# Projection weight tile prefetch: four tiles loaded in the modulation block, splits moved to later chunks, input tables merged, refill loop shifted by one pair

A Trainium2 kernel in raw Bass, reviewed for correctness before it was run.

## The reference

~~~python
import jax
import jax.numpy as jnp
from jax import lax
import numpy as np
D_MODEL = 1024
BATCH = 1
SEQ = 1024
DEPTH = 1
MIX_WIDTH = D_MODEL
GLA_WIDTH = MIX_WIDTH // 2
POOL_WIDTH = MIX_WIDTH - GLA_WIDTH
GLA_HEADS = 4
GLA_DV = GLA_WIDTH // GLA_HEADS
GLA_DK = GLA_DV // 2
GLA_KEY_WIDTH = GLA_HEADS * GLA_DK
GLA_GATE_RANK = 16
GLA_TAU = 16.0
GLA_CHUNK = 64
POOL_WINDOWS = (2, 4, 8, 16)
POOL_GROUPS = len(POOL_WINDOWS)
POOL_GROUP_WIDTH = POOL_WIDTH // POOL_GROUPS
PEER_HEADS = 8
PEER_NKEYS = 128
PEER_EXPERTS = PEER_NKEYS * PEER_NKEYS
PEER_QDIM = 256
PEER_HALF = PEER_QDIM // 2
PEER_TOPK = 16
PEER_TOKEN_BLOCK = 128
N_MOD = 6
EPS = 1e-6
IN_SIZES = (GLA_KEY_WIDTH, GLA_KEY_WIDTH, GLA_WIDTH, GLA_WIDTH, GLA_GATE_RANK, GLA_GATE_RANK, POOL_WIDTH)
IN_COLS = sum(IN_SIZES)
IN_SPLITS = tuple(int(s) for s in np.cumsum(IN_SIZES)[:-1])
kernel_name = "hybrid_gla_pool_peer_encoder_layer"
def rmsnorm(x, g):
    xf = x.astype(jnp.float32)
    y = xf * lax.rsqrt(jnp.mean(xf * xf, axis=-1, keepdims=True) + EPS)
    return (y * g.astype(jnp.float32)).astype(x.dtype)
def gla_chunked(q, k, v, log_a, strict):
    B, H, S, dk = q.shape
    dv = v.shape[-1]
    C = GLA_CHUNK
    n = S // C
    qc = q.reshape(B, H, n, C, dk).astype(jnp.float32)
    kc = k.reshape(B, H, n, C, dk).astype(jnp.float32)
    vc = v.reshape(B, H, n, C, dv).astype(jnp.float32)
    b = jnp.cumsum(log_a.reshape(B, H, n, C, dk), axis=3)
    b_last = b[:, :, :, -1:, :]
    q_dec = qc * jnp.exp(b)
    k_inv = kc * jnp.exp(-b)
    k_end = kc * jnp.exp(b_last - b)
    scores = jnp.einsum('bhnid,bhnjd->bhnij', q_dec, k_inv)
    mask = jnp.tril(jnp.ones((C, C), dtype=bool), k=-1 if strict else 0)
    scores = jnp.where(mask, scores, 0.0)
    o_intra = jnp.einsum('bhnij,bhnjv->bhniv', scores, vc)
    u = jnp.einsum('bhnjd,bhnjv->bhndv', k_end, vc)
    gamma = jnp.exp(b_last[:, :, :, 0, :])
    def step(state, inp):
        g_n, u_n = inp
        return g_n[..., None] * state + u_n, state
    init = jnp.zeros((B, H, dk, dv), jnp.float32)
    _, s_prev = lax.scan(step, init, (jnp.moveaxis(gamma, 2, 0), jnp.moveaxis(u, 2, 0)))
    s_prev = jnp.moveaxis(s_prev, 0, 2)
    o_inter = jnp.einsum('bhnid,bhndv->bhniv', q_dec, s_prev)
    return (o_intra + o_inter).reshape(B, H, S, dv)
def gla_group(q, k, v, r, af, ab, w_af, b_af, w_ab, b_ab, g_head):
    B, S, _ = q.shape
    def heads(t, d):
        return t.reshape(B, S, GLA_HEADS, d).transpose(0, 2, 1, 3)
    qh = heads(q, GLA_DK) * (GLA_DK ** -0.5)
    kh = heads(k, GLA_DK)
    vh = heads(v, GLA_DV)
    log_af = jax.nn.log_sigmoid((af @ w_af + b_af).astype(jnp.float32)) / GLA_TAU
    log_ab = jax.nn.log_sigmoid((ab @ w_ab + b_ab).astype(jnp.float32)) / GLA_TAU
    o_f = gla_chunked(qh, kh, vh, heads(log_af, GLA_DK), strict=False)
    o_b = jnp.flip(gla_chunked(jnp.flip(qh, 2), jnp.flip(kh, 2), jnp.flip(vh, 2),
                               jnp.flip(heads(log_ab, GLA_DK), 2), strict=True), 2)
    o = jnp.transpose(o_f + o_b, (0, 2, 1, 3)).astype(q.dtype)
    o = rmsnorm(o, g_head.reshape(GLA_HEADS, GLA_DV)).reshape(B, S, GLA_WIDTH)
    return o * jax.nn.silu(r)
def pool_group(p, w_pool, pool_scale):
    B, S, W = p.shape
    pf = p.astype(jnp.float32)
    cs = jnp.concatenate([jnp.zeros((B, 1, W), jnp.float32), jnp.cumsum(pf, axis=1)], axis=1)
    pos = jnp.arange(S)
    outs = []
    for gi, w in enumerate(POOL_WINDOWS):
        sl = slice(gi * POOL_GROUP_WIDTH, (gi + 1) * POOL_GROUP_WIDTH)
        lo = jnp.clip(pos - w // 2, 0, S)
        hi = jnp.clip(pos + w // 2, 0, S)
        seg = cs[:, :, sl]
        total = seg[:, hi] - seg[:, lo]
        count = (hi - lo).astype(jnp.float32)[None, :, None]
        outs.append(total / count - pf[:, :, sl])
    pooled = jnp.stack(outs, axis=2).astype(p.dtype)
    y = jnp.einsum('bsgc,gcd->bsgd', pooled, w_pool)
    return y.reshape(B, S, POOL_WIDTH) * pool_scale
def peer_ffn(h, w_q, sub_keys, u_tab, v_tab):
    B, S, D = h.shape
    T = B * S
    K = PEER_TOPK
    ht = h.reshape(T, D)
    q = (ht @ w_q).reshape(T, PEER_HEADS, 2, PEER_HALF)
    s = jnp.einsum('thpd,hpnd->thpn', q, sub_keys).astype(jnp.float32)
    vals, idx = lax.top_k(s, K)
    cand = vals[:, :, 0, :, None] + vals[:, :, 1, None, :]
    top_s, top_pos = lax.top_k(cand.reshape(T, PEER_HEADS, K * K), K)
    i1 = jnp.take_along_axis(idx[:, :, 0], top_pos // K, axis=-1)
    i2 = jnp.take_along_axis(idx[:, :, 1], top_pos % K, axis=-1)
    experts = (i1 * PEER_NKEYS + i2).reshape(T, PEER_HEADS * K)
    gates = jax.nn.softmax(top_s, axis=-1).reshape(T, PEER_HEADS * K)
    nb = T // PEER_TOKEN_BLOCK
    def block(args):
        xb, eb, gb = args
        a = jax.nn.gelu(jnp.einsum('td,ted->te', xb, u_tab[eb]), approximate=False)
        coeff = (gb * a.astype(jnp.float32)).astype(xb.dtype)
        return jnp.einsum('te,ted->td', coeff, v_tab[eb])
    y = lax.map(block, (ht.reshape(nb, PEER_TOKEN_BLOCK, D),
                        experts.reshape(nb, PEER_TOKEN_BLOCK, PEER_HEADS * K),
                        gates.reshape(nb, PEER_TOKEN_BLOCK, PEER_HEADS * K)))
    return y.reshape(B, S, D)
def setup_inputs(seed: int = 0) -> dict:
    key = jax.random.key(seed)
    ks = jax.random.split(key, 24)
    L, D = DEPTH, D_MODEL
    f32 = jnp.float32
    def nrm(k, shape, scale):
        return jax.random.normal(k, shape, f32) * scale
    def gain(k, shape):
        return 1.0 + 0.01 * jax.random.normal(k, shape, f32)
    return {
        "x": jax.random.normal(ks[0], (BATCH, SEQ, D), f32),
        "c": jax.random.normal(ks[1], (BATCH, D), f32),
        "w_mod": nrm(ks[2], (L, D, N_MOD * D), 0.5 * D ** -0.5),
        "b_mod": nrm(ks[3], (L, N_MOD * D), 0.01),
        "g_pre_mix": gain(ks[4], (L, D)),
        "g_post_mix": gain(ks[5], (L, D)),
        "w_in": nrm(ks[6], (L, D, IN_COLS), D ** -0.5),
        "w_alpha_f": nrm(ks[7], (L, GLA_GATE_RANK, GLA_KEY_WIDTH), GLA_GATE_RANK ** -0.5),
        "b_alpha_f": nrm(ks[8], (L, GLA_KEY_WIDTH), 0.01),
        "w_alpha_b": nrm(ks[9], (L, GLA_GATE_RANK, GLA_KEY_WIDTH), GLA_GATE_RANK ** -0.5),
        "b_alpha_b": nrm(ks[10], (L, GLA_KEY_WIDTH), 0.01),
        "g_gla_head": gain(ks[11], (L, GLA_WIDTH)),
        "w_pool": nrm(ks[12], (L, POOL_GROUPS, POOL_GROUP_WIDTH, POOL_GROUP_WIDTH), POOL_GROUP_WIDTH ** -0.5),
        "pool_scale": gain(ks[13], (L, POOL_WIDTH)),
        "w_out": nrm(ks[14], (L, MIX_WIDTH, D), MIX_WIDTH ** -0.5),
        "g_pre_ffn": gain(ks[15], (L, D)),
        "g_post_ffn": gain(ks[16], (L, D)),
        "w_peer_q": nrm(ks[17], (L, D, PEER_HEADS * PEER_QDIM), D ** -0.5),
        "peer_sub_keys": nrm(ks[18], (L, PEER_HEADS, 2, PEER_NKEYS, PEER_HALF), PEER_HALF ** -0.5),
        "peer_u": nrm(ks[19], (L, PEER_EXPERTS, D), D ** -0.5),
        "peer_v": nrm(ks[20], (L, PEER_EXPERTS, D), PEER_HEADS ** -0.5),
    }
def reference(x, c, w_mod, b_mod, g_pre_mix, g_post_mix, w_in, w_alpha_f, b_alpha_f, w_alpha_b, b_alpha_b,
              g_gla_head, w_pool, pool_scale, w_out, g_pre_ffn, g_post_ffn, w_peer_q, peer_sub_keys,
              peer_u, peer_v):
    cond = jax.nn.silu(c)
    for l in range(DEPTH):
        mod = cond @ w_mod[l] + b_mod[l]
        sh1, sc1, gt1, sh2, sc2, gt2 = [m[:, None, :] for m in jnp.split(mod, N_MOD, axis=-1)]
        h = rmsnorm(x, g_pre_mix[l]) * (1 + sc1) + sh1
        z = h @ w_in[l]
        q, k, v, r, af, ab, p = jnp.split(z, IN_SPLITS, axis=-1)
        o_gla = gla_group(q, k, v, r, af, ab, w_alpha_f[l], b_alpha_f[l], w_alpha_b[l], b_alpha_b[l],
                          g_gla_head[l])
        o_pool = pool_group(p, w_pool[l], pool_scale[l])
        mix = jnp.concatenate([o_gla.astype(x.dtype), o_pool.astype(x.dtype)], axis=-1) @ w_out[l]
        x = x + gt1 * rmsnorm(mix, g_post_mix[l])
        h2 = rmsnorm(x, g_pre_ffn[l]) * (1 + sc2) + sh2
        y = peer_ffn(h2, w_peer_q[l], peer_sub_keys[l], peer_u[l], peer_v[l])
        x = x + gt2 * rmsnorm(y, g_post_ffn[l])
    return x
_drawn_inputs = setup_inputs
def setup_inputs(seed=0):
    import zlib
    import numpy as np
    out = dict(_drawn_inputs(seed))
    spreads = {}
    factors = {'g_pre_mix': 2.835,
     'g_post_mix': 3.119,
     'b_alpha_f': 7.443,
     'b_alpha_b': 6.528,
     'g_gla_head': 4.303,
     'pool_scale': 3.539,
     'g_post_ffn': 8.0}
    for name, (base, spread) in spreads.items():
        noise = np.random.default_rng([zlib.crc32(name.encode()), seed]).standard_normal(out[name].shape)
        drawn = base * np.exp(spread * noise) if base else spread * noise
        out[name] = jnp.asarray(drawn.astype(out[name].dtype))
    for name, factor in factors.items():
        out[name] = (out[name] * factor).astype(out[name].dtype)
    return out
~~~

## The kernel before

This version passed the check below.

Parts that the change does not touch are left out, as marked.

~~~python
from contextlib import ExitStack
import numpy as np
import concourse.bass as bass
from concourse import mybir
F32 = mybir.dt.float32
F32R = mybir.dt.float32r
U32 = mybir.dt.uint32
ALU = mybir.AluOpType
ACT = mybir.ActivationFunctionType
AX = mybir.AxisListType.X
P = 128
D = 1024
S = 1024
KC = D // P
TT = S // P
HALF = 512
N_MOD = 6
EPS = 1e-6
GLA_HEADS, GLA_DK, GLA_DV = 4, 64, 128
PAIRS = GLA_HEADS // 2
CHUNK = 64
NCHUNK = S // CHUNK
TAU = 16.0
RANK = 16
WINDOWS = (2, 4, 8, 16)
PAD = WINDOWS[-1] // 2
HEADS, NKEYS, TOPK = 8, 128, 16
QTILES = 2 * HEADS
TOK = 16
GTOK = P // 2
BLOCK_STEPS = GTOK // TOK
STEPS = TT * HEADS
LOWEST = -3.0e38
VECS = [("b_mod", N_MOD * KC), ("g_pre_mix", KC), ("g_post_mix", KC), ("b_alpha_f", PAIRS),
        ("b_alpha_b", PAIRS), ("g_gla_head", GLA_HEADS), ("pool_scale", 4), ("g_pre_ffn", KC), ("g_post_ffn", KC)]
VCOL = {}
for _name, _n in VECS:
    VCOL[_name] = (sum(n for _, n in VCOL.values()), _n)
NVEC = sum(n for _, n in VECS)
MOD_TILES = N_MOD * KC
MOD_FIRST = 2 * KC
MOD_LOAD = 3
MOD_PER_PAIR = 5
QKRP = 12
def split_hi(act, hi, raw):
    return act.activation(hi, raw, ACT.Copy)
def split_lo(dve, lo, raw, hi):
    return dve.tensor_tensor(lo, raw, hi.bitcast(F32), ALU.subtract)
def chunk_product(pe, acc, w_hi, w_lo, a_hi, a_lo, k):
    wh, wl = w_hi[:, k * P:(k + 1) * P], w_lo[:, k * P:(k + 1) * P]
    for w, a, first, last in ((wh, a_hi, k == 0, False), (wh, a_lo, False, False), (wl, a_hi, False, k == KC - 1)):
        for half in range(2):
            cols = slice(half * HALF, (half + 1) * HALF)
            done = pe.matmul(acc[:, cols], w, a[:, k, cols], start=first, stop=last)
    return done
def tile_product(pe, acc, w_hi, w_lo, a_hi, a_lo):
    for k in range(KC):
        done = chunk_product(pe, acc, w_hi, w_lo, a_hi, a_lo, k)
    return done
class Layer:
    def __init__(self, nc, t_in, out):
        self.nc, self.i, self.out = nc, t_in, out
def layer(nc, t_in, out):
    g = Layer(nc, t_in, out)
    with ExitStack() as ctx:
        def sem(name):
            return ctx.enter_context(nc.semaphore(name))
        def small(name, shape, dt=F32):
            return ctx.enter_context(nc.sbuf_tensor(name, shape, dt))
        g.sem = sem
        g.x1_d = nc.dram_tensor("x1_d", (TT, P, D), F32, kind="Internal").ap()
        g.s_d = nc.dram_tensor("s_d", (TT * HEADS, P, 2, NKEYS), F32, kind="Internal").ap()
        g.act_d = nc.dram_tensor("act_d", (NKEYS, P, S), F32, kind="Internal").ap()
        g.gate_d = nc.dram_tensor("gate_d", (S // GTOK, P, NKEYS, GTOK), F32, kind="Internal").ap()
# ... lines 75 to 87 left out
        base = nc.sbuf_base
        base = (base() if callable(base) else base)
        base = (base + 1023) // 1024 * 1024
        g.at = lambda name, kb, shape, dt=F32: nc.alloc_sbuf_tensor_at(name, shape, dt, offset=base + int(kb * 1024))
        g.a_hi = g.at("a_hi", 128, [P, KC, S], F32R)
        g.a_lo = g.at("a_lo", 160, [P, KC, S], F32R)
        with nc.psum_tensor("acc_b0", [P, S], F32) as acc0, nc.psum_tensor("acc_b1", [P, S], F32) as acc1:
# ... lines 95 to 105 left out
def modulation(g):
    nc, i, sem = g.nc, g.i, g.sem
    early = MOD_TILES - MOD_PER_PAIR * QKRP // 2
    x = g.at("x", 0, [P, TT, D])
    w_mod = g.at("w_mod", 32, [P, early, D])
    hf = [g.at(f"hf{s}", 104 + 4 * s, [P, S]) for s in range(2)]
    junk = g.at("junk_a", 112, [P, D])
    g.silu_row = g.at("silu_row", 124, [P, D])
    consts_in, vecs_in, c_in = sem("consts_in"), sem("vecs_in"), sem("c_in")
    x_in = [sem(f"x_in{t}") for t in range(TT)]
    w_mod_in = [sem(f"w_mod_in{s}") for s in range(early // MOD_LOAD)]
    silu_ready, eps_ready, ssq_ready, root_ready, xn_ready = (sem(n) for n in (
        "silu_ready", "eps_ready", "ssq_ready", "root_ready", "xn_ready"))
    cols_ready = sem("cols_ready")
    g.w_raw = [g.at(f"w_raw{s}", 68 + 4 * s, [P, D]) for s in range(2)]
    g.w_hi = [g.at(f"w_hi{s}", 76 + 4 * s, [P, D], F32R) for s in range(2)]
    g.w_lo = [g.at(f"w_lo{s}", 84 + 4 * s, [P, D], F32R) for s in range(2)]
    g.w_raw_in = [sem(f"w_raw_in{s}") for s in range(2)]
    g.w_hi_ready, g.w_lo_ready = sem("w_hi_ready"), sem("w_lo_ready")
    mod_used, chunk_tp, hf_ready, chunk_hi, chunk_ready = (sem(n) for n in (
        "mod_used", "chunk_tp", "hf_a", "chunk_hi", "chunk_ready"))
    g.z_done = sem("z_done")
    shift = g.mod[:, 0:KC]
    with nc.psum_tensor("tp_a0", [P, S], F32) as tp0, nc.psum_tensor("tp_a1", [P, S], F32) as tp1, nc.Block() as block:
        tp = [tp0, tp1]
        @block.sync
        def _(sp):
            sp.dma_start(g.silu_row[:], i["c"].to_broadcast([P, D])).then_inc(c_in, 16)
            for t in range(TT):
                sp.dma_start(x[:, t, :], i["x"][t * P:(t + 1) * P, :]).then_inc(x_in[t], 16)
            sp.dma_start(g.vecs[:], i["vecs"]).then_inc(vecs_in, 16)
            sp.dma_start(g.consts[:], i["consts"]).then_inc(consts_in, 16)
            for s in range(early // MOD_LOAD):
                tiles = slice(s * MOD_LOAD, (s + 1) * MOD_LOAD)
                sp.dma_start(w_mod[:, tiles, :], i["w_mod"][tiles].rearrange("n p d -> p n d")).then_inc(w_mod_in[s], 16)
            sp.wait_ge(mod_used, 15)
            for n in range(2):
                sp.dma_start(g.w_raw[n][:], i["w_qkrp"][n]).then_inc(g.w_raw_in[n], 16)
        @block.scalar
        def _(act):
            act.wait_ge(c_in, 16)
            act.activation(g.silu_row[:], g.silu_row[:], ACT.Silu).then_inc(silu_ready, 1)
            for t in range(TT):
                act.wait_ge(x_in[t], 16)
                if t:
                    act.wait_ge(ssq_ready, t)
                act.activation(junk[:], x[:, t, :], ACT.Square, accum_out=g.ssq[:, t:t + 1]).then_inc(ssq_ready, 1)
            act.wait_ge(ssq_ready, TT)
            act.wait_ge(eps_ready, 1)
            act.activation(g.rstd[:, 0:TT], g.ssq[:, 0:TT], ACT.Sqrt, scale=1.0 / D, bias=g.eps[:]).then_inc(root_ready, 1)
            act.wait_ge(cols_ready, 1)
            for k in range(KC):
                act.wait_ge(chunk_tp, k + 1)
                if k >= 2:
                    act.wait_ge(chunk_ready, k - 1)
                act.activation(hf[k % 2][:], tp[k % 2][:], ACT.Identity, bias=shift[:, k:k + 1],
                               scale=g.scale1[:, k:k + 1]).then_inc(hf_ready, 1)
                if k < 2:
                    act.wait_ge(g.w_raw_in[k], 16)
                    split_hi(act, g.w_hi[k][:], g.w_raw[k][:]).then_inc(g.w_hi_ready, 1)
        @block.vector
        def _(dve):
            dve.memset(g.eps[:], EPS).then_inc(eps_ready, 1)
            dve.wait_ge(root_ready, 1)
            dve.reciprocal(g.rstd[:, 0:TT], g.rstd[:, 0:TT])
            dve.drain()
            for t in range(TT):
                last = dve.tensor_scalar(x[:, t, :], x[:, t, :], g.rstd[:, t:t + 1], None, ALU.mult)
            last.then_inc(xn_ready, 1)
            dve.wait_ge(silu_ready, 1)
            for n in range(MOD_FIRST):
                dve.wait_ge(w_mod_in[n // MOD_LOAD], 16)
                mod_column(g, dve, n, w_mod[:, n, :]).then_inc(mod_used, 1)
            dve.wait_ge(vecs_in, 16)
            dve.drain()
            dve.tensor_tensor(g.mod[:, 0:MOD_FIRST], g.mod[:, 0:MOD_FIRST], g.vec("b_mod")[:, 0:MOD_FIRST], ALU.add)
            dve.drain()
            dve.scalar_tensor_tensor(g.scale1[:], g.mod[:, KC:2 * KC], 1.0, g.vec("g_pre_mix"), ALU.add, ALU.mult)\
               .then_inc(cols_ready, 1)
            for n in range(MOD_FIRST, early):
                dve.wait_ge(w_mod_in[n // MOD_LOAD], 16)
                mod_column(g, dve, n, w_mod[:, n, :])
            for k in range(KC):
                dve.wait_ge(hf_ready, k + 1)
                dve.tensor_copy(g.a_hi[:, k, :], hf[k % 2][:]).then_inc(chunk_hi, 1)
                dve.wait_ge(chunk_hi, k + 1)
                split_lo(dve, g.a_lo[:, k, :], hf[k % 2][:], g.a_hi[:, k, :]).then_inc(chunk_ready, 1)
                if k < 2:
                    dve.wait_ge(g.w_hi_ready, k + 1)
                    split_lo(dve, g.w_lo[k][:], g.w_raw[k][:], g.w_hi[k][:]).then_inc(g.w_lo_ready, 1)
        @block.tensor
        def _(pe):
            pe.wait_ge(consts_in, 16)
            pe.wait_ge(xn_ready, 1)
            for k in range(KC + 1):
                if k < KC:
                    if k >= 2:
                        pe.wait_ge(hf_ready, k - 1)
                    for t in range(TT):
                        last = pe.transpose(tp[k % 2][:, t * P:(t + 1) * P], x[:, t, k * P:(k + 1) * P], g.ident)
                    last.then_inc(chunk_tp, 1)
                if k >= 1:
                    pe.wait_ge(chunk_ready, k)
                    pe.wait_ge(g.w_lo_ready, 2)
                    for n in range(2):
                        last = chunk_product(pe, g.acc_b[n], g.w_hi[n], g.w_lo[n], g.a_hi, g.a_lo, k - 1)
                        if k == KC:
                            last.then_inc(g.z_done, 1)
def projections(g):
    nc, i, sem = g.nc, g.i, g.sem
    g.z = g.at("z", 0, [P, QKRP, S])
    g.za = g.at("za", 48, [P, S])
    g.v = g.at("v", 52, [P, TT, GLA_HEADS * GLA_DV])
    raw, w_hi, w_lo, raw_in, hi_ready, lo_ready = g.w_raw, g.w_hi, g.w_lo, g.w_raw_in, g.w_hi_ready, g.w_lo_ready
    wv_hi = g.at("wv_hi", 92, [P, KC, HALF], F32R)
    wv_lo = g.at("wv_lo", 108, [P, KC, HALF], F32R)
    w_mod = g.at("w_mod_b", 104, [P, MOD_PER_PAIR, D])
    spread = g.at("spread", 192, [P, KC // 2, P])
    w_mod_in = sem("w_mod_b_in")
    width = S + 2 * PAD
    win = [g.at(f"win{n}", 76 + 4.125 * n, [P, width]) for n in range(2)]
    pooled = g.at("pooled", 84.25, [P, S])
    w_pool = g.at("w_pool", 88.25, [P, 4, P])
    edges = g.at("edges", 90.25, [P, 4, 2 * PAD])
    edge_tmp = g.at("edge_tmp", 90.5, [P, 2 * PAD])
    pool_in, silu_done, pooled_ready, pool_mm, pool_out = (sem(n) for n in (
        "pool_in", "silu_r", "pooled_ready", "pool_mm", "pool_out"))
    POOL_AT = {2: 0, 4: 1, 6: 2}
    ROWS_AT = {4: 0, 6: 1, 7: 2}
    mod_done, cols_ready, spread_ready, rows_ps, rows_ready = (sem(n) for n in (
        "mod_b_done", "cols_b_ready", "spread_ready", "rows_ps", "rows_ready"))
    early = MOD_TILES - MOD_PER_PAIR * QKRP // 2
    tile_done, tile_out = g.z_done, sem("z_out")
    v_done, v_out = sem("v_done"), sem("v_out")
    VP = KC * HALF // D
    LOADS = QKRP + 2 * 1 + VP
    acc = g.acc_b
    with nc.psum_tensor("rows", [P, HALF], F32) as rows, nc.Block() as block:
        piece = lambda t, n: t[:, 2 * n:2 * n + 2, :].rearrange("p a b -> p (a b)")
        @block.sync
        def _(sp):
            late = i["w_mod"].rearrange("n p d -> p n d")
            sp.dma_start(w_mod[:], late[:, early:early + MOD_PER_PAIR, :]).then_inc(w_mod_in, 16)
            with sp.Fori(1, QKRP // 2) as r:
                for s in range(2):
                    sp.wait_ge(lo_ready, (r - 1) * 2 + s + 1)
                    sp.dma_start(raw[s][:], i["w_qkrp"][r * 2 + s]).then_inc(raw_in[s], 16)
                sp.wait_ge(mod_done, r)
                sp.dma_start(w_mod[:], late[:, bass.ds(early + r * MOD_PER_PAIR, MOD_PER_PAIR), :]).then_inc(w_mod_in, 16)
            for n in range(QKRP, QKRP + 1 + VP):
                sp.wait_ge(lo_ready, n - 1)
                src = i["w_rank"] if n == QKRP else i["w_v"][n - QKRP - 1]
                sp.dma_start(raw[n % 2][:], src).then_inc(raw_in[n % 2], 16)
            sp.wait_ge(tile_done, QKRP)
            sp.dma_start(w_pool[:], i["w_pool"]).then_inc(pool_in, 16)
            sp.dma_start(edges[:], i["edges"]).then_inc(pool_in, 16)
        @block.scalar
        def _(act):
            def split(s, count):
                act.wait_ge(raw_in[s], count)
                split_hi(act, w_hi[s][:], raw[s][:]).then_inc(hi_ready, 1)
            def evacuate(n, s, dst):
                act.wait_ge(tile_done, n + 1)
                act.activation(dst, acc[s][:], ACT.Copy).then_inc(tile_out, 1)
            with act.Fori(0, QKRP // 2 - 1) as r:
                for s in range(2):
                    evacuate(2 * r + s, s, g.z[:, bass.ds(2 * r + s, 1), :])
                    split(s, (r + 2) * 16)
            evacuate(QKRP - 2, 0, g.z[:, QKRP - 2, :])
            split(0, (QKRP // 2 + 1) * 16)
            for n in range(VP):
                m = QKRP + 1 + n
                act.wait_ge(raw_in[m % 2], (m // 2 + 1) * 16)
                split_hi(act, piece(wv_hi, n), raw[m % 2][:]).then_inc(hi_ready, 1)
            evacuate(QKRP - 1, 1, g.z[:, QKRP - 1, :])
            evacuate(QKRP, 0, g.za[:])
            act.wait_ge(tile_out, QKRP)
            act.activation(g.z[:, 4:8, :], g.z[:, 4:8, :], ACT.Silu).then_inc(silu_done, 1)
            def pool_group_out(n):
                act.wait_ge(pool_mm, n + 1)
                act.activation(g.z[:, 8 + n, :], acc[0][:], ACT.Copy, scale=g.vec("pool_scale")[:, n:n + 1])\
                   .then_inc(pool_out, 1)
# ... lines 288 to 294 left out
        def _(dve):
            def split(n, s):
                dve.wait_ge(hi_ready, n + 1)
                split_lo(dve, w_lo[s][:], raw[s][:], w_hi[s][:]).then_inc(lo_ready, 1)
            def mod_columns(r):
                dve.wait_ge(w_mod_in, (r + 1) * 16)
                for s in range(MOD_PER_PAIR):
                    last = mod_column(g, dve, early + r * MOD_PER_PAIR + s, w_mod[:, s, :])
                last.then_inc(mod_done, 1)
            with dve.Fori(0, QKRP // 2 - 1) as r:
                mod_columns(r)
                for s in range(2):
                    split(2 * (r + 1) + s, s)
            mod_columns(QKRP // 2 - 1)
            split(QKRP, 0)
            dve.drain()
            for n in range(VP):
                m = QKRP + 1 + n
                dve.wait_ge(hi_ready, m + 1)
                split_lo(dve, piece(wv_lo, n), raw[m % 2][:], piece(wv_hi, n)).then_inc(lo_ready, 1)
            rest = slice(MOD_FIRST, MOD_TILES)
            dve.tensor_tensor(g.mod[:, rest], g.mod[:, rest], g.vec("b_mod")[:, rest], ALU.add)
# ... lines 317 to 327 left out
            def pool_group(n, w):
                p = g.z[:, 8 + n, :]
                dve.drain()
                dve.tensor_copy(win[0][:, PAD:PAD + S], p)
                src, dst, m, lo, hi = win[0], win[1], 1, 0, width
                while m < w:
                    left, right = (1, 0) if m == 1 else (m // 2, m // 2)
                    lo, hi = lo + left, hi - right
                    dve.drain()
                    dve.tensor_tensor(dst[:, lo:hi], src[:, lo - left:hi - left], src[:, lo + right:hi + right], ALU.add)
                    src, dst, m = dst, src, 2 * m
                if n:
                    dve.wait_ge(pool_mm, n)
                dve.drain()
                body = src[:, PAD:PAD + S]
                dve.scalar_tensor_tensor(pooled[:], body, 1.0 / w, p, ALU.mult, ALU.subtract)
                for e in range(2):
                    cols = slice(0, PAD) if e == 0 else slice(S - PAD, S)
                    dve.tensor_tensor(edge_tmp[:, e * PAD:(e + 1) * PAD], src[:, PAD + cols.start:PAD + cols.stop],
                                      edges[:, n, e * PAD:(e + 1) * PAD], ALU.mult)
                dve.drain()
                for e in range(2):
                    cols = slice(0, PAD) if e == 0 else slice(S - PAD, S)
                    last = dve.tensor_tensor(pooled[:, cols], edge_tmp[:, e * PAD:(e + 1) * PAD], p[:, cols], ALU.subtract)
                last.then_inc(pooled_ready, 1)
                if n < 3:
                    dve.drain()
                    dve.memset(win[0][:, 0:PAD], 0.0)
                    dve.memset(win[0][:, PAD + S:width], 0.0)
            dve.wait_ge(tile_done, QKRP + 1)
            dve.wait_ge(tile_out, QKRP + 1)
            dve.memset(win[0][:], 0.0)
            dve.memset(win[1][:], 0.0)
# ... lines 361 to 367 left out
        def _(pe):
# ... lines 369 to 375 left out
            def pool_product(n):
                pe.wait_ge(pooled_ready, n + 1)
                if n:
                    pe.wait_ge(pool_out, n)
                else:
                    pe.wait_ge(tile_out, QKRP + 1)
                for half in range(2):
                    cols = slice(half * HALF, (half + 1) * HALF)
                    last = pe.matmul(acc[0][:, cols], w_pool[:, n, :], pooled[:, cols], start=True, stop=True)
                last.then_inc(pool_mm, 1)
            with pe.Fori(1, QKRP // 2) as r:
                for s in range(2):
                    pe.wait_ge(lo_ready, 2 * r + s + 1)
                    tile_product(pe, acc[s], w_hi[s], w_lo[s], g.a_hi, g.a_lo).then_inc(tile_done, 1)
            pe.wait_ge(lo_ready, QKRP + 1)
            tile_product(pe, acc[0], w_hi[0], w_lo[0], g.a_hi, g.a_lo).then_inc(tile_done, 1)
            pe.wait_ge(lo_ready, QKRP + 1 + VP)
            pe.wait_ge(tile_out, QKRP)
            for t in range(TT):
                if t >= 2:
# ... lines 396 to 409 left out
def decays(g):
# ... lines 411 to 428 left out
    with ExitStack() as banks:
        lps = [banks.enter_context(nc.psum_tensor(f"logit{n}", [P, S], F32)) for n in range(PAIRS)]
# ... lines 431 to 452 left out
        def _(act):
# ... lines 454 to 463 left out
            for d in range(2):
# ... lines 465 to 467 left out
                act.wait_ge(tail_ready, d + 1)
                b = prefix if d == 0 else e_end
                act.activation(flat(e_q), flat(b), ACT.Exp, scale=1.0 / TAU).then_inc(exps_ready, 1)
                act.activation(flat(e_inv), flat(b), ACT.Exp, scale=-1.0 / TAU).then_inc(exps_ready, 1)
# ... lines 472 to 476 left out
        def _(dve):
            def logit(d):
                bias = g.vec("b_alpha_f" if d == 0 else "b_alpha_b")
                dve.wait_ge(logits, d + 1)
                for pair in range(PAIRS):
# ... lines 482 to 485 left out
            for d in range(2):
# ... lines 487 to 494 left out
                for pair in range(PAIRS):
                    total = last_of(prefix, pair).to_broadcast([P, NCHUNK, CHUNK])
                    if d == 0:
                        last = dve.tensor_tensor(chunks(tail, pair), total, chunks(prefix, pair), ALU.subtract)
                    else:
                        dve.tensor_tensor(tail[:, pair, :], prefix[:, pair, :], la[:, pair, :], ALU.subtract)
                        dve.drain()
# ... lines 502 to 513 left out
def attention(g):
# ... lines 515 to 526 left out
    with ExitStack() as banks:
        bank = lambda name: banks.enter_context(nc.psum_tensor(name, [P, 4, P], F32))
# ... lines 529 to 645 left out
MIX_ORDER = (4, 5, 6, 7, 0, 1, 2, 3)
WO_RING = 4
def mix_out(g):
# ... lines 649 to 667 left out
    with ExitStack() as banks:
        otp = [banks.enter_context(nc.psum_tensor(f"otp{n}", [P, KC, P], F32)) for n in range(2)]
        mps = [banks.enter_context(nc.psum_tensor(f"mps{n}", [P, D], F32)) for n in range(2)]
# ... lines 671 to 673 left out
        def _(sp):
            for n in range(WO_RING, KC):
                sp.wait_ge(wo_lo_ready, n - WO_RING + 1)
                sp.dma_start(raw[n % WO_RING][:], i["w_out"][:, MIX_ORDER[n], :]).then_inc(wo_in[n % WO_RING], 16)
            sp.wait_ge(ot_ps, GLA_HEADS)
            for t in range(TT):
# ... lines 680 to 695 left out
        def _(pool):
            for n in range(KC - GLA_HEADS):
                k = MIX_ORDER[n]
                pool.wait_ge(m_hi_ready, n + 1)
                split_lo(pool, m_lo[:, k, :], g.z[:, 4 + k, :], m_hi[:, k, :]).then_inc(pooled_lo, 1)
        @block.scalar
        def _(act):
            for n, k in enumerate(MIX_ORDER):
                act.wait_ge(wo_in[n % WO_RING], 16 * (n // WO_RING + 1))
                split_hi(act, wo_hi[:, k, :], raw[n % WO_RING][:]).then_inc(wo_hi_ready, 1)
                if k < GLA_HEADS:
                    act.wait_ge(mf_ready, k + 1)
                split_hi(act, m_hi[:, k, :], mf[k][:] if k < GLA_HEADS else g.z[:, 4 + k, :]).then_inc(m_hi_ready, 1)
            def modulate(t):
                act.wait_ge(xt_ps, t + 1)
# ... lines 711 to 716 left out
                act.wait_ge(hf_ready, t + 1)
                split_hi(act, g.a_hi[:, :, t * P:(t + 1) * P], hf[t % 2][:]).then_inc(a_hi_ready, 1)
            for t in range(TT):
                act.wait_ge(mixed, t + 1)
# ... lines 721 to 735 left out
        def _(dve):
# ... lines 737 to 740 left out
            for n, k in enumerate(MIX_ORDER):
                dve.wait_ge(wo_hi_ready, n + 1)
                split_lo(dve, wo_lo[:, k, :], raw[n % WO_RING][:], wo_hi[:, k, :]).then_inc(wo_lo_ready, 1)
                if k < GLA_HEADS:
                    dve.wait_ge(m_hi_ready, n + 1)
                    split_lo(dve, m_lo[:, k, :], mf[k][:], m_hi[:, k, :]).then_inc(heads_lo, 1)
            def modulated(t):
                dve.wait_ge(a_hi_ready, t + 1)
                cols = slice(t * P, (t + 1) * P)
                split_lo(dve, g.a_lo[:, :, cols], hf[t % 2][:], g.a_hi[:, :, cols]).then_inc(a_ready, 1)
            for t in range(TT):
                dve.wait_ge(mix_root, t + 1)
# ... lines 753 to 819 left out
def split_query(g, act, s):
    act.wait_ge(g.wq_in[s], 16)
    split_hi(act, g.wq_hi[s][:], g.wq_raw[s][:]).then_inc(g.wq_hi_ready, 1)
def split_query_lo(g, dve, s):
    dve.wait_ge(g.wq_hi_ready, s + 1)
    split_lo(dve, g.wq_lo[s][:], g.wq_raw[s][:], g.wq_hi[s][:]).then_inc(g.wq_lo_ready, 1)
def topk_buffers(g):
    g.s_work = g.at("s_work", 96, [P, 2, NKEYS])
# ... lines 828 to 892 left out
def retrieval_scores(g):
# ... lines 894 to 911 left out
    with ExitStack() as banks:
        acc = [banks.enter_context(nc.psum_tensor(f"acc_q{n}", [P, S], F32)) for n in range(2)]
        sps = [banks.enter_context(nc.psum_tensor(f"s_ps{n}", [P, TT, NKEYS], F32)) for n in range(2)]
        block = banks.enter_context(nc.Block())
        @block.sync
        def _(sp):
# ... lines 918 to 928 left out
            with sp.Fori(0, HEADS - 1) as r:
                for s in range(2):
                    sp.wait_ge(lo_ready, 2 * r + s + 1)
                    sp.dma_start(raw[s][:], i["w_q"][2 * (r + 1) + s]).then_inc(raw_in[s], 16)
                store(r)
            store(HEADS - 1)
        @block.scalar
        def _(act):
            def split(s, count):
                act.wait_ge(raw_in[s], count)
                split_hi(act, w_hi[s][:], raw[s][:]).then_inc(hi_ready, 1)
            def evacuate(n, s):
                act.wait_ge(q_done, n + 1)
# ... lines 942 to 947 left out
            for s in range(2):
                act.wait_ge(g.u_in[s], 16)
                split_hi(act, g.u_hi[s][:], g.u_raw[s][:]).then_inc(g.u_hi_ready, 1)
            evacuate(QTILES - 1, 1)
        @block.vector
        def _(dve):
            def split(n, s):
                dve.wait_ge(hi_ready, n + 1)
                split_lo(dve, w_lo[s][:], raw[s][:], w_hi[s][:]).then_inc(lo_ready, 1)
            def scores_out(n, s):
                dve.wait_ge(s_done, n + 1)
# ... lines 959 to 967 left out
            for s in range(2):
                dve.wait_ge(g.u_hi_ready, s + 1)
                split_lo(dve, g.u_lo[s][:], g.u_raw[s][:], g.u_hi[s][:]).then_inc(g.u_lo_ready, 1)
            for s in range(2):
                scores_out(QTILES - 2 + s, s)
        @block.tensor
        def _(pe):
            def product(n, s):
                pe.wait_ge(lo_ready, n + 1)
                tile_product(pe, acc[s], w_hi[s], w_lo[s], g.a_hi, g.a_lo).then_inc(q_done, 1)
            def score(n, s):
                pe.wait_ge(q_out, n + 1)
# ... lines 980 to 993 left out
ROUNDS = S // HALF
RT = TT // ROUNDS
RING = 4
GROUP = 4
UNROLL = 2 * GROUP
# ... lines 999 to 1011 left out
def expert_sweep_1(g):
# ... lines 1013 to 1027 left out
    BANKS = 4
    PER = TOK // 2 // BANKS
    BANK_ORDER = [*range(1, BANKS), 0]
    with ExitStack() as banks:
        acc = [banks.enter_context(nc.psum_tensor(f"acc_u{n}", [P, S], F32)) for n in range(2)]
        gps_all = banks.enter_context(nc.psum_tensor("gate_ps", [P, TOK // 2, 2, NKEYS], F32))
# ... lines 1034 to 1056 left out
        def _(sp):
# ... lines 1058 to 1062 left out
            def step(j, h, half, b, topk, more, switch, opening=False):
                if more:
                    for s in range(2):
                        sp.wait_ge(lo_ready, 2 * b + s + 1)
                        sp.dma_start(raw[s][:], i["u"][2 * (b + 1) + s]).then_inc(raw_in[s], 16)
                else:
                    sp.wait_ge(gate_stored[0], (TT + 1) * 16)
# ... lines 1070 to 1097 left out
        def _(act):
            def split(s, count):
                act.wait_ge(raw_in[s], count)
                split_hi(act, w_hi[s][:], raw[s][:]).then_inc(hi_ready, 1)
            act.wait_ge(g.shifted, 1)
            act.activation(g.gates[:], g.gates[:], ACT.Exp).then_inc(g.exps, 1)
# ... lines 1104 to 1119 left out
        def _(dve):
            def split(n, s):
                dve.wait_ge(hi_ready, n + 1)
                split_lo(dve, w_lo[s][:], raw[s][:], w_hi[s][:]).then_inc(lo_ready, 1)
            def take_slots(turn):
                dve.wait_ge(slots_ps, turn)
# ... lines 1126 to 1146 left out
            def step(j, h, half, b, topk, more, switch, opening=False):
# ... lines 1148 to 1162 left out
                if more:
                    if topk and not (switch and isinstance(j, int)):
                        dve.wait_ge(s_in, (b + 2) * 16)
                    compare(b + 1, 0 if switch else (h + 1) * TOK, 0)
                gates_out(1)
                if more:
# ... lines 1169 to 1171 left out
        def _(pe):
            flat = lambda a: a.rearrange("p a b -> p (a b)")
            def transpose_slots():
                for n, src in enumerate((flat(g.chosen[:, 0]), flat(g.chosen[:, 1]), flat(g.gates[:]))):
                    last = pe.transpose(gps[0][:, n // 2, n % 2, :], src, g.ident)
                last.then_inc(slots_ps, 1)
            pe.sem_inc(gate_ps, 2 * BANKS)
            def step(j, h, half, b, topk, more, switch, opening=False):
                for s in range(2):
                    pe.wait_ge(lo_ready, 2 * b + s + 1)
                    tile_product(pe, acc[s], w_hi[s], w_lo[s], g.a_hi, g.a_lo).then_inc(tile_done, 1)
                    pe.wait_ge(gate_out, 2 * b + s + 1)
                    if opening and s == 0:
# ... lines 1185 to 1190 left out
                    for n in BANK_ORDER:
                        if n == 0:
                            pe.wait_ge(slots_out, j + (2 if switch and s else 1))
                        for t in range(n * PER, (n + 1) * PER):
                            last = pe.matmul(gps[n][:, t % PER], onehot_1[s][:, t, :], onehot_2[s][:, t], start=True, stop=True)
                        last.then_inc(gate_ps, 1)
            run(pe, step, opening=True)
def expert_sweep_2(g):
    nc, i, sem = g.nc, g.i, g.sem
    N = NKEYS
# ... lines 1201 to 1214 left out
    with ExitStack() as banks:
        yps = [banks.enter_context(nc.psum_tensor(f"y_ps{n}", [P, D], F32)) for n in range(RT)]
        block = banks.enter_context(nc.Block())
        @block.sync
        def _(sp):
# ... lines 1220 to 1228 left out
            for r in range(ROUNDS):
                for part in range(2):
                    with sp.Fori(part * N // UNROLL // 2 if r or part else 1, (part + 1) * N // UNROLL // 2) as q:
                        for s in range(UNROLL):
                            refill(r, UNROLL * q + s, s)
# ... lines 1234 to 1250 left out
        def _(act):
            def prepare(m, s, turn, free=True):
                act.wait_ge(v_in[s % RING], turn * 16)
                if free:
                    act.wait_ge(used, m - 1)
                split_hi(act, v_hi[s % 2][:], v_raw[s % RING][:]).then_inc(vhi_r, 1)
                act.wait_ge(cf_r, m + 1)
                split_hi(act, c_hi[s % 2][:], cf[s % 2][:]).then_inc(chi_r, 1)
            def finish(r, t):
                n = r * RT + t
                act.wait_ge(tile_summed, n + 1)
                if t == 0:
                    act.wait_ge(out_stored, r * RT * 16) if r else act.wait_ge(g.gate_stored[1], (TT + 1) * 16)
                act.activation(y[:, t, :], yps[t][:], ACT.Copy).then_inc(y_out, 1)
                if n:
# ... lines 1266 to 1282 left out
        def _(dve):
            def prepare(m, s, turn, gate_turn):
# ... lines 1285 to 1290 left out
                dve.wait_ge(vhi_r, m + 1)
                split_lo(dve, v_lo[s % 2][:], v_raw[s % RING][:], v_hi[s % 2][:]).then_inc(vlo_r, 1)
                dve.wait_ge(chi_r, m + 1)
                split_lo(dve, c_lo[s % 2][:], cf[s % 2][:], c_hi[s % 2][:]).then_inc(clo_r, 1)
            def finish(r, t):
                n = r * RT + t
# ... lines 1297 to 1314 left out
        def _(pe):
            def product(r, n, s, first=False, last=False):
# ... lines 1317 to 1324 left out
                        for half in range(2):
                            cols = slice(half * HALF, (half + 1) * HALF)
                            done = pe.matmul(yps[t][:, cols], c, v[s][:, cols], start=first and k == 0, stop=last and k == 2)
                    if last:
                        done.then_inc(tile_summed, 1)
                if last:
                    pe.wait_ge(tile_summed, (r + 1) * RT)
                    pe.sem_inc(used, 1)
                else:
                    done.then_inc(used, 1)
            for r in range(ROUNDS):
                for n in range(UNROLL):
                    product(r, n, n % 2, first=n == 0)
                with pe.Fori(1, N // UNROLL - 1) as q:
                    for s in range(UNROLL):
                        product(r, UNROLL * q + s, s % 2)
                for s in range(UNROLL):
                    product(r, N - UNROLL + s, s % 2, last=s == UNROLL - 1)
def lay_out(a):
    f = np.ascontiguousarray
    one = {k: np.asarray(v)[0] for k, v in a.items() if k not in ("x", "c")}
    cols = lambda v: np.asarray(v).reshape(-1, P).T
    tiles = lambda w, n: f(w.reshape(KC, P, n, P).transpose(2, 1, 0, 3).reshape(n, P, KC * P))
    rows = lambda w: f(w.reshape(-1, P, w.shape[1]).transpose(1, 0, 2))
    w_in = one["w_in"]
    kw, vw = GLA_HEADS * GLA_DK, GLA_HEADS * GLA_DV
    at = np.cumsum([0, kw, kw, vw, vw, RANK, RANK, D - vw])
    q, k, v, r, af, ab, p = (w_in[:, at[n]:at[n + 1]] for n in range(7))
    rank = np.zeros((D, P), np.float32)
    rank[:, 0:RANK], rank[:, 64:64 + RANK] = af, ab
    w_alpha = np.zeros((P, kw), np.float32)
    w_alpha[0:RANK], w_alpha[64:64 + RANK] = one["w_alpha_f"], one["w_alpha_b"]
    j, t = np.meshgrid(np.arange(P), np.arange(P), indexing="ij")
    same = j // CHUNK == t // CHUNK
    consts = np.concatenate([np.eye(P), np.broadcast_to(np.arange(P), (P, P)), same & (j <= t), same & (j > t)], 1)
    reset = np.broadcast_to((np.arange(S) % CHUNK != 0), (P, S))
    pos = np.r_[0:PAD, S - PAD:S]
    edges = np.stack([1.0 / (np.clip(pos + w // 2, 0, S) - np.clip(pos - w // 2, 0, S)) for w in WINDOWS])
    return {
        "x": f(np.asarray(a["x"])[0]),
        "vecs": f(np.concatenate([cols(one[n]) for n, _ in VECS], 1)),
        "consts": f(consts.astype(np.float32)),
        "reset": f(reset.astype(np.float32)),
        "edges": f(np.broadcast_to(edges.astype(np.float32), (P, len(WINDOWS), 2 * PAD))),
        "c": f(np.asarray(a["c"])),
        "w_mod": f(one["w_mod"].T.reshape(MOD_TILES, P, D)),
        "w_qkrp": tiles(np.concatenate([q, k, r, p], 1), QKRP),
        "w_rank": tiles(rank, 1)[0],
        "w_v": f(v.reshape(4, 2, P, vw).transpose(0, 2, 1, 3).reshape(4, P, 2 * vw)),
        "w_alpha": w_alpha,
        "w_pool": f(one["w_pool"].transpose(1, 0, 2)),
        "w_out": rows(one["w_out"]),
        "w_q": tiles(one["w_peer_q"], QTILES),
        "keys": f(one["peer_sub_keys"].reshape(QTILES, NKEYS, P).transpose(2, 0, 1)),
        "u": f(one["peer_u"].reshape(NKEYS, NKEYS, KC, P).transpose(1, 3, 2, 0).reshape(NKEYS, P, KC * P)),
        "v": f(one["peer_v"].reshape(NKEYS, NKEYS, D).transpose(1, 0, 2)),
    }
def kernel(**inputs):
    import concourse.bacc as bacc
    from concourse.bass_utils import run_bass_kernel_spmd
    nc = bacc.Bacc("TRN2", target_bir_lowering=False, num_devices=1)
    arrays = {f"in_{n}": a for n, a in lay_out(inputs).items()}
    t_in = {n[3:]: nc.dram_tensor(n, a.shape, F32, kind="ExternalInput").ap() for n, a in arrays.items()}
    out = nc.dram_tensor("out", (S, D), F32, kind="ExternalOutput").ap()
    layer(nc, t_in, out)
    r = run_bass_kernel_spmd(nc, [arrays], core_ids=[0])
    return r.results[0]["out"].reshape(1, S, D)
~~~

## The change

The modulation block should prefetch four projection weight tiles instead of two, so the projections block opens with its second pair already loaded. The high/low splits of the first pair move from chunks 0 and 1 to chunks 2 and 3, so that the first activation chunks reach the TensorEngine sooner. The q/k/r/p tiles, the rank tile and the first v piece are packed into one `w_tiles` table. The refill loop can then run one pair further ahead with a uniform index.

~~~diff
--- before.py
+++ after.py
@@ -138,10 +138,12 @@
             for s in range(early // MOD_LOAD):
                 tiles = slice(s * MOD_LOAD, (s + 1) * MOD_LOAD)
                 sp.dma_start(w_mod[:, tiles, :], i["w_mod"][tiles].rearrange("n p d -> p n d")).then_inc(w_mod_in[s], 16)
             sp.wait_ge(mod_used, 15)
-            for n in range(2):
-                sp.dma_start(g.w_raw[n][:], i["w_qkrp"][n]).then_inc(g.w_raw_in[n], 16)
+            for n in range(4):
+                if n >= 2:
+                    sp.wait_ge(g.w_lo_ready, n - 1)
+                sp.dma_start(g.w_raw[n % 2][:], i["w_tiles"][n]).then_inc(g.w_raw_in[n % 2], 16)
         @block.scalar
         def _(act):
             act.wait_ge(c_in, 16)
             act.activation(g.silu_row[:], g.silu_row[:], ACT.Silu).then_inc(silu_ready, 1)
@@ -159,11 +161,11 @@
                 if k >= 2:
                     act.wait_ge(chunk_ready, k - 1)
                 act.activation(hf[k % 2][:], tp[k % 2][:], ACT.Identity, bias=shift[:, k:k + 1],
                                scale=g.scale1[:, k:k + 1]).then_inc(hf_ready, 1)
-                if k < 2:
-                    act.wait_ge(g.w_raw_in[k], 16)
-                    split_hi(act, g.w_hi[k][:], g.w_raw[k][:]).then_inc(g.w_hi_ready, 1)
+                if k in (2, 3):
+                    act.wait_ge(g.w_raw_in[k - 2], 16)
+                    split_hi(act, g.w_hi[k - 2][:], g.w_raw[k - 2][:]).then_inc(g.w_hi_ready, 1)
         @block.vector
         def _(dve):
             dve.memset(g.eps[:], EPS).then_inc(eps_ready, 1)
             dve.wait_ge(root_ready, 1)
@@ -189,11 +191,11 @@
                 dve.wait_ge(hf_ready, k + 1)
                 dve.tensor_copy(g.a_hi[:, k, :], hf[k % 2][:]).then_inc(chunk_hi, 1)
                 dve.wait_ge(chunk_hi, k + 1)
                 split_lo(dve, g.a_lo[:, k, :], hf[k % 2][:], g.a_hi[:, k, :]).then_inc(chunk_ready, 1)
-                if k < 2:
-                    dve.wait_ge(g.w_hi_ready, k + 1)
-                    split_lo(dve, g.w_lo[k][:], g.w_raw[k][:], g.w_hi[k][:]).then_inc(g.w_lo_ready, 1)
+                if k in (2, 3):
+                    dve.wait_ge(g.w_hi_ready, k - 1)
+                    split_lo(dve, g.w_lo[k - 2][:], g.w_raw[k - 2][:], g.w_hi[k - 2][:]).then_inc(g.w_lo_ready, 1)
         @block.tensor
         def _(pe):
             pe.wait_ge(consts_in, 16)
             pe.wait_ge(xn_ready, 1)
@@ -246,16 +248,16 @@
         def _(sp):
             late = i["w_mod"].rearrange("n p d -> p n d")
             sp.dma_start(w_mod[:], late[:, early:early + MOD_PER_PAIR, :]).then_inc(w_mod_in, 16)
             with sp.Fori(1, QKRP // 2) as r:
-                for s in range(2):
-                    sp.wait_ge(lo_ready, (r - 1) * 2 + s + 1)
-                    sp.dma_start(raw[s][:], i["w_qkrp"][r * 2 + s]).then_inc(raw_in[s], 16)
                 sp.wait_ge(mod_done, r)
                 sp.dma_start(w_mod[:], late[:, bass.ds(early + r * MOD_PER_PAIR, MOD_PER_PAIR), :]).then_inc(w_mod_in, 16)
-            for n in range(QKRP, QKRP + 1 + VP):
+                for s in range(2):
+                    sp.wait_ge(lo_ready, r * 2 + s + 1)
+                    sp.dma_start(raw[s][:], i["w_tiles"][(r + 1) * 2 + s]).then_inc(raw_in[s], 16)
+            for n in range(QKRP + 2, QKRP + 1 + VP):
                 sp.wait_ge(lo_ready, n - 1)
-                src = i["w_rank"] if n == QKRP else i["w_v"][n - QKRP - 1]
+                src = i["w_v"][n - QKRP - 1]
                 sp.dma_start(raw[n % 2][:], src).then_inc(raw_in[n % 2], 16)
             sp.wait_ge(tile_done, QKRP)
             sp.dma_start(w_pool[:], i["w_pool"]).then_inc(pool_in, 16)
             sp.dma_start(edges[:], i["edges"]).then_inc(pool_in, 16)
@@ -1351,8 +1353,9 @@
     at = np.cumsum([0, kw, kw, vw, vw, RANK, RANK, D - vw])
     q, k, v, r, af, ab, p = (w_in[:, at[n]:at[n + 1]] for n in range(7))
     rank = np.zeros((D, P), np.float32)
     rank[:, 0:RANK], rank[:, 64:64 + RANK] = af, ab
+    w_v = f(v.reshape(4, 2, P, vw).transpose(0, 2, 1, 3).reshape(4, P, 2 * vw))
     w_alpha = np.zeros((P, kw), np.float32)
     w_alpha[0:RANK], w_alpha[64:64 + RANK] = one["w_alpha_f"], one["w_alpha_b"]
     j, t = np.meshgrid(np.arange(P), np.arange(P), indexing="ij")
     same = j // CHUNK == t // CHUNK
@@ -1367,11 +1370,10 @@
         "reset": f(reset.astype(np.float32)),
         "edges": f(np.broadcast_to(edges.astype(np.float32), (P, len(WINDOWS), 2 * PAD))),
         "c": f(np.asarray(a["c"])),
         "w_mod": f(one["w_mod"].T.reshape(MOD_TILES, P, D)),
-        "w_qkrp": tiles(np.concatenate([q, k, r, p], 1), QKRP),
-        "w_rank": tiles(rank, 1)[0],
-        "w_v": f(v.reshape(4, 2, P, vw).transpose(0, 2, 1, 3).reshape(4, P, 2 * vw)),
+        "w_tiles": np.concatenate([tiles(np.concatenate([q, k, r, p, rank], 1), QKRP + 1), w_v[0:1]]),
+        "w_v": w_v,
         "w_alpha": w_alpha,
         "w_pool": f(one["w_pool"].transpose(1, 0, 2)),
         "w_out": rows(one["w_out"]),
         "w_q": tiles(one["w_peer_q"], QTILES),
~~~

## The check

The check is the build for the chip, then a run in the instruction-level simulator with its race detector on. The run must end, and the outputs must be finite and agree with the reference within bounds. The ways it can end:

A. it passes
B. a data race: two accesses to the same memory (SBUF, PSUM or DRAM) that nothing orders, a PSUM bank conflict among them
C. a semaphore race: a wait that different increments can meet, or an increment or clear that is not ordered with a wait and can change what the wait sees
D. deadlock or hang: instructions wait on each other for ever, whether the build finds the cycle, the simulator stops, or the run times out
E. NaN or inf turns up in an output or on the way
F. wrong values: finite, but they differ from the reference by more than the check allows
G. a read of memory that was never written or still holds another tile's data, or an access out of bounds
H. the build refuses the kernel: no space, an operand or instruction that the hardware rules do not allow, or a check of the builder such as low-precision accumulation
I. the chip stops the program with an error

## The review, before the run

**Least trusted place: the chunk pipeline in `modulation`, where the split moved and the PE loop did not.** Every engine runs its own stream in order and meets the others only through semaphores (the Trainium skill, "Trainium Architecture — The Big Picture").

PE trip by trip, over `for k in range(KC + 1)`:
- k=0: eight transposes of chunk 0, then `chunk_tp` = 1.
- k=1: eight transposes of chunk 1, then `chunk_tp` = 2. PE next meets `pe.wait_ge(chunk_ready, k)` with 1, then `pe.wait_ge(g.w_lo_ready, 2)`. Both stand before the chunk 2 transposes.

ScalarE:
- k=0 and k=1 pass `chunk_tp` 1 and 2, and `hf_ready` reaches 2. No weight split happens on these trips any more.
- k=2 begins with `act.wait_ge(chunk_tp, k + 1)`, which is 3. Only PE's k=2 transposes supply that.
- `split_hi(act, g.w_hi[k - 2][:], ...)` comes after that wait, so `w_hi_ready` stays 0.

VectorE:
- k=0 and k=1 finish, and `chunk_ready` = 2.
- k=2 waits for `hf_ready` 3, which ScalarE cannot give. The `w_lo` splits sit behind it at k=2 and k=3, so `w_lo_ready` stays 0.

SP has issued n=0 and n=1, then waits for `g.w_lo_ready` 1 before n=2.

The cycle is PE (`w_lo_ready` ≥ 2) → VectorE (`hf_ready` ≥ 3) → ScalarE (`chunk_tp` ≥ 3) → PE. Nothing else increments `w_lo_ready` before this point. In the old code the splits sat at k=0 and k=1, which need only `chunk_tp` 2. PE had already posted that before its wait, so the old order closed. With the splits at k=2 and k=3, `w_lo_ready` = 2 needs the transposes of chunk 3, while PE stops after chunk 1.

**Could something else fail sooner?**
- Space: `early` = 48 − 30 = 18, so `w_mod` spans 32 to 104 KB. `w_raw`, `w_hi` and `w_lo` cover 68 to 92 KB, which are tiles 9 to 14. `sp.wait_ge(mod_used, 15)` frees tiles 0 to 14 before the first load. Safe.
- `w_raw` reuse: load n=2 waits for `w_lo_ready` 1, which follows both reads of `w_raw[0]`. Load n=3 likewise waits for 2. Safe.
- `w_raw_in` counts: ScalarE's wait for 16 precedes the second load through `w_hi_ready` and `w_lo_ready`. No ambiguous wait.
- PSUM `tp`: PE waits for `hf_ready` k−1 before overwriting bank pair k%2. Unchanged.
- Host tables: 256+256+512+512+128 = 1664 = 13×128 columns. `tiles(..., QKRP + 1)` gives (13, 128, 1024), and `w_v[0:1]` is (1, 128, 1024). The concatenation has 14 tiles.
- No visible code still uses `w_qkrp` or `w_rank`.

**Projections, had they been reached:**
- SP r=1..5 waits for `lo_ready` 2r+s+1 and loads tile 2(r+1)+s, that is tiles 4 to 13. Each wait matches the split that frees the slot.
- ScalarE's `(r + 2) * 16` finds its second load already issued in `modulation`.
- The rank tile is raw[0]'s seventh load, matching `(QKRP // 2 + 1) * 16`.
- The tail n=14..16 waits for `lo_ready` 13..15 and loads v pieces 1 to 3.
- Moving the `mod_done` wait ahead of the raw loads is harmless: VectorE runs `mod_columns(r)` before the splits of that trip.
- Numerics keep the same operands and the same product order.

The later accounting closes; the fault is confined to the opening pipeline. It blocks on every run, independent of data and timing, before any product is issued. The simulator should stop with PE, ScalarE, VectorE and SP all waiting.

Chances: A 2%, B 1%, C 1%, D 94%, E 0%, F 1%, G 0%, H 1%, I 0%.

Forecast: D.

## The result

The version deadlocked.

~~~text
DeadlockException: Deadlock detected!
simulate(): machine quiescent with 52 timeline(s) still parked — deadlock:
  core 0 I-126: parked on SemWait { wait: SyncWait { sync_type: semaphore, id: 128, ant_name: Some("chunk_tp"), wait_mode: sem_ge_imm, wait_value: Some(3), wait_reg: None }, receive_overhead_ns: 4 }
  core 0 I-212: parked on SemWait { wait: SyncWait { sync_type: semaphore, id: 129, ant_name: Some("hf_a"), wait_mode: sem_ge_imm, wait_value: Some(3), wait_reg: None }, receive_overhead_ns: 7 }
  core 0 I-214: parked on DeviceAcquire { device: Engine { engine: DVE, component: WAIT_STAGE }, role: OTHER, parts: DeviceParts { mask: 65535, mode: 0 } }
  core 0 I-216: parked on DeviceAcquire { device: Engine { engine: DVE, component: WAIT_STAGE }, role: OTHER, parts: DeviceParts { mask: 65535, mode: 0 } }
  core 0 I-218: parked on DeviceAcquire { device: Engine { engine: DVE, component: WAIT_STAGE }, role: OTHER, parts: DeviceParts { mask: 65535, mode: 0 } }
  core 0 I-220: parked on DeviceAcquire { device: Engine { engine: DVE, component: WAIT_STAGE }, role: OTHER, parts: DeviceParts { mask: 65535, mode: 0 } }
  core 0 I-222: parked on DeviceAcquire { device: Engine { engine: DVE, component: WAIT_STAGE }, role: OTHER, parts: DeviceParts { mask: 65535, mode: 0 } }
  core 0 I-224: parked on DeviceAcquire { device: Engine { engine: DVE, component: WAIT_STAGE }, role: OTHER, parts: DeviceParts { mask: 65535, mode: 0 } }
  core 0 I-226: parked on DeviceAcquire { device: Engine { engine: DVE, component: WAIT_STAGE }, role: OTHER, parts: DeviceParts { mask: 65535, mode: 0 } }
  core 0 I-228: parked on DeviceAcquire { device: Engine { engine: DVE, component: WAIT_STAGE }, role: OTHER, parts: DeviceParts { mask: 65535, mode: 0 } }
  core 0 I-236: parked on DeviceAcquire { device: Engine { engine: DVE, component: ISSUE_QUEUE }, role: OTHER, parts: DeviceParts { mask: 65535, mode: 0 } }
  core 0 I-261: parked on DeviceAcquire { device: Engine { engine: PE, component: WAIT_STAGE }, role: OTHER, parts: DeviceParts { mask: 65535, mode: 0 } }
  core 0 I-261: parked on SemWait { wait: SyncWait { sync_type: semaphore, id: 126, ant_name: Some("w_lo_ready"), wait_mode: sem_ge_imm, wait_value: Some(2), wait_reg: None }, receive_overhead_ns: 29 }
  core 0 I-262: parked on DeviceAcquire { device: Engine { engine: PE, component: WAIT_STAGE }, role: OTHER, parts: DeviceParts { mask: 65535, mode: 0 } }
  core 0 I-263: parked on DeviceAcquire { device: Engine { engine: PE, component: WAIT_STAGE }, role: OTHER,
~~~

## The repair

A later version passed the same check. Against the failing version:

~~~diff
--- before.py
+++ after.py
@@ -193,31 +193,32 @@
                 dve.wait_ge(chunk_hi, k + 1)
                 split_lo(dve, g.a_lo[:, k, :], hf[k % 2][:], g.a_hi[:, k, :]).then_inc(chunk_ready, 1)
                 if k in (2, 3):
                     dve.wait_ge(g.w_hi_ready, k - 1)
                     split_lo(dve, g.w_lo[k - 2][:], g.w_raw[k - 2][:], g.w_hi[k - 2][:]).then_inc(g.w_lo_ready, 1)
         @block.tensor
         def _(pe):
             pe.wait_ge(consts_in, 16)
             pe.wait_ge(xn_ready, 1)
-            for k in range(KC + 1):
+            lag = 3
+            for k in range(KC + lag):
                 if k < KC:
                     if k >= 2:
                         pe.wait_ge(hf_ready, k - 1)
                     for t in range(TT):
                         last = pe.transpose(tp[k % 2][:, t * P:(t + 1) * P], x[:, t, k * P:(k + 1) * P], g.ident)
                     last.then_inc(chunk_tp, 1)
-                if k >= 1:
-                    pe.wait_ge(chunk_ready, k)
+                if k >= lag:
+                    pe.wait_ge(chunk_ready, k - lag + 1)
                     pe.wait_ge(g.w_lo_ready, 2)
                     for n in range(2):
-                        last = chunk_product(pe, g.acc_b[n], g.w_hi[n], g.w_lo[n], g.a_hi, g.a_lo, k - 1)
-                        if k == KC:
+                        last = chunk_product(pe, g.acc_b[n], g.w_hi[n], g.w_lo[n], g.a_hi, g.a_lo, k - lag)
+                        if k == KC + lag - 1:
                             last.then_inc(g.z_done, 1)
 def projections(g):
     nc, i, sem = g.nc, g.i, g.sem
     g.z = g.at("z", 0, [P, QKRP, S])
     g.za = g.at("za", 48, [P, S])
     g.v = g.at("v", 52, [P, TT, GLA_HEADS * GLA_DV])
     raw, w_hi, w_lo, raw_in, hi_ready, lo_ready = g.w_raw, g.w_hi, g.w_lo, g.w_raw_in, g.w_hi_ready, g.w_lo_ready
     wv_hi = g.at("wv_hi", 92, [P, KC, HALF], F32R)
     wv_lo = g.at("wv_lo", 108, [P, KC, HALF], F32R)
~~~

## Which parts matter

Each of these was run through the same check:

- only the part of the repair at lines 202 to 202 (from `for k in range(KC + 1):`) of the failing version: was refused by the build ("IndexError: slice (Some(1024), Some(1152), None) for dimension 1 is out of range [0, 1024] for [128, 1024] /   line 96, in layer: modulation(g) /   line 198, in modulation: @block.tensor")

## Why

**The fault.** The change moved both weight splits of the first pair from `if k < 2:` to `if k in (2, 3):`, in the ScalarE stream and in the VectorE stream. The PE loop kept its product one chunk behind its transposes, `if k >= 1:`, and kept `pe.wait_ge(g.w_lo_ready, 2)` in front of the first product. After the move that wait needs work that PE itself has not yet enabled.

Each stream in code order:

- PE, k=0: it transposes chunk 0 and `chunk_tp` becomes 1.
- PE, k=1: it transposes chunk 1 and `chunk_tp` becomes 2. It then waits for `chunk_ready` 1 and `w_lo_ready` 2. The transposes of k=2, which would make `chunk_tp` 3, stand after these waits.
- ScalarE, k=0 and k=1: `hf_ready` becomes 2 and no weight is split. At k=2 it waits for `chunk_tp` 3. The `split_hi` of k=2 stands after that wait, and the one of k=3 further on.
- VectorE, k=0 and k=1: `chunk_ready` becomes 2. At k=2 it waits for `hf_ready` 3. The `split_lo` that would make `w_lo_ready` 1 stands after that wait, and the second is on trip 3.

So PE waits for VectorE, VectorE for ScalarE and ScalarE for PE. The semaphore waits printed in the message are these three: `chunk_tp` at value 3, `hf_a` (the semaphore held in `hf_ready`) at value 3, and `w_lo_ready` at value 2. The `DeviceAcquire` lines on the DVE and PE wait stages and the DVE issue queue are instructions of those two engines held up as well; one of them carries the id of the `w_lo_ready` wait itself, I-261.

The earlier version closed because its splits lay on trips 0 and 1. Those need only `chunk_tp` 2, which PE had posted before it waited.

**The repair.** It lets the product trail by `lag = 3`. At k=3 PE has posted `chunk_tp` 4 before it meets `w_lo_ready` 2. Its own waits in the loop before that post, `hf_ready` 1 and 2, are met by ScalarE trips 0 and 1. ScalarE can then run trips 2 and 3 with both `split_hi`, and VectorE both `split_lo`. The cycle is removed, not hidden: no wait was dropped, and the product of each chunk still waits for the same `chunk_ready` count and for `w_lo_ready` 2.

By the same count a lag of 2 would still block. PE would stop after `chunk_tp` 3, while the second split needs 4 (not run).

The edits belong together. The loop must run to `KC + lag` so that the last chunks are multiplied. The gate, the `chunk_ready` count and the chunk index must follow `lag`. The test for `z_done` moves to the last trip, so that the increment stays on the last product.

The run of the loop line alone shows this. With the old index `k - 1`, trip 9 asks for chunk 8, columns 1024 to 1152 of a 1024-wide tile, which is the printed `IndexError`. That run was refused before simulation, so it says nothing about the deadlock. The remaining lines without the loop line were not run.

**What has nothing to do with it.** The repair leaves the four-tile prefetch, the `w_tiles` table and the shifted refill loop as they were, and the repaired version passed.

**Not settled.** Moving the splits back to `k < 2` and keeping the rest of the change should also break the cycle (not run). The printed message is cut off, so where SP was parked is not shown; by the code it waits for `w_lo_ready` 1 before its third weight tile load.

## On a chip

It should hang there too, since the cycle lies in the instruction streams and depends neither on timing nor on data. The Trainium skill, "Debugging Trainium Hangs", lists an unsatisfiable set of semaphore waits among the causes of a hang and says that an execute which outlives its timeout ends as `NRT_TIMEOUT` or status 1204. No chip run is shown.

## The review in hindsight

The review was right. The deciding step was to list PE's k=1 trip in code order and note of the two waits, "Both stand before the chunk 2 transposes." Then it followed the new place of the splits back to `chunk_tp` 3. It predicted the three semaphores and values that the tool printed.

It also compared with the old code, where the splits needed only `chunk_tp` 2, and so explained why the untouched PE loop had worked before. It stated that `w_lo_ready` 2 needs the transposes of chunk 3, and a lag of 3 provides just that.

Its accounting of the `projections` block is supported by the later pass, because the repair changed only the PE loop of `modulation`. Its remark that SP would be waiting too follows from the code, but the cut-off message does not show it. No real flaw is visible.

## What to carry to other kernels

When a piece of work moves to a later trip of a pipelined loop on one engine, look up each wait on its semaphore in the other engines. Count which trip of the waiting engine must already have been posted for the moved work to start. If the wait stands in code order before that post, and nothing else makes the post, the streams lock. Here the consumer's lag grew with the move; when a lag grows, check too that the buffers between hold the extra trips, as `a_hi` and `a_lo` do here with every chunk. When a lag changes, shift the loop bound, the gate, the index and the last-trip test together: here the longer bound alone was refused as out of range.
